# A change to a kernel

A Trainium2 kernel in raw Bass. Each change is traced through the code before it is run; then its result is given, and at the end why.

## The inputs

From the reference program:

~~~python
D_MODEL = 1024
BATCH = 1
SEQ = 1024
DEPTH = 2
GRID_W = 64
CTX_LEN = 256
CHUNK = 64
LN_EPS = 1e-5
GLA_WIDTH = D_MODEL // 2
GLA_HEADS = 4
GLA_DV = GLA_WIDTH // GLA_HEADS
GLA_DK = GLA_DV // 2
GLA_GATE_RANK = 16
GLA_GATE_NORM = 16.0
GLA_SIZES = (GLA_HEADS * GLA_DK, GLA_HEADS * GLA_DK, GLA_WIDTH, GLA_WIDTH, GLA_GATE_RANK, GLA_GATE_RANK)
GLA_COLS = sum(GLA_SIZES)
RWKV_WIDTH = D_MODEL // 2
RWKV_HEAD_DIM = 64
RWKV_HEADS = RWKV_WIDTH // RWKV_HEAD_DIM
RWKV_DECAY_RANK = 64
RWKV_ICLR_RANK = 64
RWKV_DECAY_SCALE = 0.6065306597
RWKV_GN_EPS = 64e-5
RWKV_SIZES = (RWKV_WIDTH, RWKV_WIDTH, RWKV_WIDTH, RWKV_WIDTH, RWKV_DECAY_RANK, RWKV_DECAY_RANK, RWKV_ICLR_RANK, RWKV_ICLR_RANK)
RWKV_COLS = sum(RWKV_SIZES)
EVEN_IN = GLA_COLS + RWKV_COLS
EVEN_OUT = GLA_WIDTH + RWKV_WIDTH
MLSTM_INNER = 2 * D_MODEL
MLSTM_HEADS = 4
MLSTM_DH = MLSTM_INNER // MLSTM_HEADS
QKV_BLOCK = 4
CONV_K = 3
kernel_name = 'hybrid_gla_rwkv7_mlstm_prefix_flow_block'
~~~

The reference program's inputs, by name, type and shape:

~~~text
x: float32 [1, 1024, 1024]
c: float32 [1, 1024]
ctx: float32 [1, 256, 1024]
c_ctx: float32 [1024]
mod_w: float32 [2, 1024, 3072]
mod_b: float32 [2, 3072]
ln_g: float32 [2, 1024]
ln_b: float32 [2, 1024]
e_w_in: float32 [1, 1024, 3872]
e_w_out: float32 [1, 1024, 1024]
gla_wa2_f: float32 [1, 16, 256]
gla_ba_f: float32 [1, 256]
gla_wa2_b: float32 [1, 16, 256]
gla_ba_b: float32 [1, 256]
gla_norm_g: float32 [1, 128]
rwkv_mu: float32 [1, 2304]
rwkv_w0_f: float32 [1, 512]
rwkv_ww2_f: float32 [1, 64, 512]
rwkv_w0_b: float32 [1, 512]
rwkv_ww2_b: float32 [1, 64, 512]
rwkv_a0_f: float32 [1, 512]
rwkv_wa2_f: float32 [1, 64, 512]
rwkv_a0_b: float32 [1, 512]
rwkv_wa2_b: float32 [1, 64, 512]
rwkv_k_k: float32 [1, 512]
rwkv_k_a: float32 [1, 512]
rwkv_r_k: float32 [1, 512]
rwkv_gn_g: float32 [1, 512]
rwkv_gn_b: float32 [1, 512]
o_w_in: float32 [1, 1024, 4096]
o_w_out: float32 [1, 2048, 1024]
ml_conv_w: float32 [1, 3, 3, 1, 2048]
ml_conv_b: float32 [1, 2048]
ml_wq: float32 [1, 512, 4, 4]
ml_wk: float32 [1, 512, 4, 4]
ml_wv: float32 [1, 512, 4, 4]
ml_wi_f: float32 [1, 6144, 4]
ml_bi_f: float32 [1, 4]
ml_wf_f: float32 [1, 6144, 4]
ml_bf_f: float32 [1, 4]
ml_wi_b: float32 [1, 6144, 4]
ml_bi_b: float32 [1, 4]
ml_wf_b: float32 [1, 6144, 4]
ml_bf_b: float32 [1, 4]
ml_norm_g: float32 [1, 2048]
ml_skip: float32 [1, 2048]
~~~

## The kernel

This version passes the check below. Parts that the changes do not touch are left out, as marked.

~~~python
from contextlib import ExitStack, contextmanager
import numpy as np
import concourse.bass as bass
from concourse import mybir
F32 = mybir.dt.float32
F32R = mybir.dt.float32r
I32 = mybir.dt.int32
ALU = mybir.AluOpType
ACT = mybir.ActivationFunctionType
P = 128
D = 1024
CTX = 256
SEQ = 1024
T = CTX + SEQ
# ... lines 15 to 17 left out
CH = 128
NCH = T // CH
CTXCH = CTX // CH
# ... lines 21 to 24 left out
HALF = DEC * CH / 2
# ... lines 26 to 28 left out
RR, RK, RV, RG, RWL, RAL = 1568, 2080, 2592, 3104, 3616, 3744
E_IN = 3872
INNER = 2048
NT1 = INNER // P
# ... lines 33 to 39 stand in the diff
    one = np.float32
    def lr(b):
        return ((p // (2 * b) == f // (2 * b)) & (p % (2 * b) < b) & (f % (2 * b) >= b)).astype(one)
    c = {"ident": np.eye(P, dtype=one), "ones": np.ones((P, P), one)}
    c["side"] = ((p % 4) == np.arange(4)[None]).astype(one)
# ... lines 45 to 52 stand in the diff
    c["eye64"] = ((p % 64) == np.arange(64)[None]).astype(one)
    return c
def const_layout():
    at, n = {}, 0
# ... lines 57 to 63 stand in the diff
    G.count += 1
    return f"{name}_{G.count}"
@contextmanager
def phase(nc, names):
# ... lines 68 to 103 left out
GATE_PIECES = [(2, 512, 256, 0), (3, 0, 512, 256), (3, 512, 256, 768)]
# ... lines 105 to 114 left out
        last = pe.transpose(G.PS[:, bank + i // 4, (i % 4) * P:(i % 4 + 1) * P], modrow[:, i * P:(i + 1) * P], G.c("ident"))
# ... lines 116 to 120 left out
def gate_matmul(pe, G, out, modrow, w, piece):
    g, at, n, _ = GATE_PIECES[piece]
# ... lines 123 to 129 left out
def setup_phase(nc, A, G, xnat):
    with ExitStack() as ctx:
        def sb(n, s):
            return ctx.enter_context(nc.sbuf_tensor(n, s, F32))
# ... lines 134 to 140 left out
        PS = G.PS
        sems = "consts x_in c_in c_ps rows_in zeroed modb_in w0 w1 w2 w3 w4 w5 w6 w7 cols cols_sb cond_sb mod_ps mod_row vec_ps vec_sb gate_ps gate_sb stored"
        with phase(nc, sems) as (block, s):
# ... lines 144 to 164 left out
            def _(act):
# ... lines 166 to 172 left out
                for j, (name, at) in enumerate(PAIR_PARAMS):
                    act.dma_start(rows[j:j + 3 * NPAIR + 1:NPAIR, 0, :],
                                  A.p[name][0, at:at + 512].rearrange("(i n) -> i n", n=P)).then_inc(s["rows_in"], 16)
# ... lines 176 to 181 left out
                one = [A.p["ml_conv_w"][0, t // 3, t % 3, 0] for t in range(9)] + \
# ... lines 183 to 189 left out
            def _(pe):
                pe.wait_ge(s["consts"], 16)
                pe.wait_ge(s["c_in"], 32)
                pe.transpose(PS[:, 6, 0:16], c_rows[:], G.c("ident")[0:16, 0:16]).then_inc(s["c_ps"], 1)
# ... lines 194 to 214 left out
            def _(dve):
# ... lines 216 to 229 left out
                for w in range(2):
                    for j, (_, _, n, at) in enumerate(GATE_PIECES):
                        dve.wait_ge(s["gate_ps"], 3 * w + j + 1)
                        dve.tensor_copy(gate[:, w, at:at + n], PS[:, 4 + j, 0:n]).then_inc(s["gate_sb"], 1)
def modulate_split(nc, G, layer, xnat, hi, lo, full, first_loads, n_first, first_high, first_low):
    PS = G.PS
    jobs = [(k, at, w) for k in range(KT) for at, w in ((0, CTX), (CTX, 512), (CTX + 512, 512))]
    with phase(nc, "w_in small_in turned taken hi_ok lo_dve lo_pool w_hi w_lo") as (block, s):
        def low_part(eng, n):
            k, at, w = jobs[n]
# ... lines 240 to 279 left out
def project_split(pe, PS, bank, wh, wl, hh, hl, pieces, at=0):
# ... lines 281 to 287 left out
def flat(PS, bank, rows=P, n=T):
# ... lines 289 to 301 left out
def shift_mix(dve, step, raw, out, keep, mus, done=None, value=0):
# ... lines 303 to 335 left out
    PS = G.PS
# ... lines 337 to 436 left out
            step = Steps(dve, s["step"])
# ... lines 438 to 447 left out
def project_phase(nc, A, G, xnat, hi, lo, LW, LA):
    win = A.p["e_w_in"][0].rearrange("(k p) n -> p k n", p=P)
    with ExitStack() as ctx:
        def sb(n, s, t=F32):
            return ctx.enter_context(nc.sbuf_tensor(n, s, t))
# ... lines 453 to 471 left out
        more = sb("pair_bufs", [P, 6, T])
# ... lines 473 to 478 left out
        PS = G.PS
# ... lines 480 to 487 left out
        def load_w(sp, n, sem):
            at = TILES0[n][2]
# ... lines 490 to 496 left out
        last = len(TILES0) - 1
        sems = ("w_in0 w_in1 hi_ok lo_ok prod evicted mixed posted stored0 stored1 step consts lr_in k_in r_in v_in "
                "pp_ps by_act by_dve sq_ok c_ok ln_ok root e_ok pl_ok ready0 ready1 rk_ok kh_ok st0 st1 st_pl st_bonus pstep half_ok")
        with phase(nc, sems) as (block, s):
# ... lines 501 to 576 left out
            def _(pe):
                def prep_product(name, p):
                    for i in range(3):
                        x, bank = piece_of(name, p, i)
# ... lines 581 to 618 left out
            def _(act):
# ... lines 620 to 629 left out
                def sigmoids(p, d):
                    if p:
                        act.wait_ge(st[d], 64 * p)
                    for name, dst, j in ((f"w{d}", sg[d], J_W0 + d), (f"a{d}", aa[d], J_A0 + d)):
                        for i in range(3):
                            x, bank = piece_of(name, p, i)
# ... lines 636 to 688 left out
            def _(dve):
                step = Steps(dve, s["step"])
# ... lines 691 to 714 left out
                def prep(n):
# ... lines 716 to 718 left out
                    if k == 0 and p:
                        dve.wait_ge(s["v_in"], 16 * p)
                        for i in range(3):
                            x, bank = piece_of("bonus", p - 1, i)
# ... lines 723 to 725 left out
                    if k == 1:
# ... lines 727 to 734 left out
                        for i in range(3):
                            x, bank = piece_of("ksum", p, i)
# ... lines 737 to 792 left out
def rwkv_units(nc, A, G):
    with ExitStack() as ctx:
        def sb(n, s):
            return ctx.enter_context(nc.sbuf_tensor(n, s, F32))
# ... lines 797 to 800 left out
        U, Ut, tmp = sb("blocks", [P, 32, 32]), sb("blocks_t", [P, 32, 32]), sb("block_tmp", [P, 256])
# ... lines 802 to 806 left out
        S = sb("S_rwkv", [P, 2, NCH, 64])
# ... lines 808 to 810 left out
        PS = G.PS
# ... lines 812 to 821 left out
        def part(c, at, d=0, n=P):
# ... lines 823 to 830 left out
        with phase(nc, sems) as (block, s):
            ld = [s[f"ld{c}"] for c in range(NCH)]
            @block.sync
            def _(sp):
# ... lines 835 to 851 left out
                def blocks_out(n):
                    def back(dst, src, k):
                        sp.dma_start(dst, src[10 * k:10 * k + 10].rearrange("b s t -> s b t")).then_inc(s["x_in"], 16)
                    def away(src, dst, sem):
# ... lines 856 to 916 left out
            def _(pe):
                def scores(m, x, bank):
                    n, c = chunk(m)
                    for d in range(2):
                        for j, y in enumerate((S_AT, S_RT)):
                            for h in range(2):
                                q = slice(64 * h, 64 * h + 64)
                                last = pe.matmul(PS[:, bank + h, (2 * d + j) * P:(2 * d + j + 1) * P],
                                                 part(c, x, d)[q], part(c, y, d)[q], start=True, stop=True)
                    return last
# ... lines 927 to 1083 left out
                def readout(p, i):
                    if i == 0:
                        pe.wait_ge(s["ch_sb"], CHAIN * (p + 1))
                    else:
                        pe.wait_ge(s["rd_sb"], 3 * p + i)
                    for c in range(4 * i, min(4 * i + 4, NCH)):
                        for d in range(2):
                            for h in range(2):
                                q = slice(64 * h, 64 * h + 64)
                                last = pe.matmul(PS[q, 7, (c % 4) * P:(c % 4 + 1) * P], S[q, d, c], QT[q, c, d],
                                                 start=(d == 0), stop=(d == 1))
                    last.then_inc(s["rd_ps"], 1)
# ... lines 1096 to 1165 left out
            def _(act):
# ... lines 1167 to 1192 left out
                def out(m):
# ... lines 1194 to 1197 left out
                    act.activation(Y[:, c * CH:c * CH + CH], PS[:, out_bank(m) + 1, 0:P], ACT.Copy).then_inc(s["out_act"], 1)
# ... lines 1199 to 1204 left out
                def root(p, i):
# ... lines 1206 to 1244 left out
            def _(pool):
# ... lines 1246 to 1250 left out
                pool.memset(S[:], 0.0).then_inc(s["zero"], 1)
# ... lines 1252 to 1267 left out
            def _(dve):
                step = Steps(dve, s["step"])
# ... lines 1270 to 1282 left out
                        last = dve.tensor_tensor(AR[m % 2][:, h].rearrange("p a b c -> p (a b c)"), PS[:, 2 + h, :], G.c("score"), ALU.mult)
# ... lines 1284 to 1307 left out
                def out(m):
# ... lines 1309 to 1315 left out
                    dve.tensor_tensor(GT[:, c], b2[:, 256:384].rearrange("p (d t) -> p d t", d=2),
                                      G.c("eye64")[:, None, :].broadcast_to([P, 2, 64]), ALU.add).then_inc(s["out_dve"], 1)
# ... lines 1318 to 1324 left out
                def readout(p, i):
                    t, w = pieces(i)
                    dve.wait_ge(s["rd_ps"], 3 * p + i + 1)
                    if i == 0:
                        dve.wait_ge(s["out_act"], NCH * (p + 1))
                        if p:
                            dve.wait_ge(s["st"], 16 * p)
                    dve.tensor_tensor(yc[:, t], PS[:, 7, 0:w], Y[:, t], ALU.add).then_inc(s["rd_sb"], 1)
# ... lines 1333 to 1383 left out
                for i in range(3):
                    readout(3, i)
                for i in range(3):
                    mean(3, i)
                for i in range(3):
# ... lines 1389 to 1394 stand in the diff
        def sb(n, s):
            return ctx.enter_context(nc.sbuf_tensor(n, s, F32))
# ... lines 1397 to 1403 stand in the diff
        o, sq = sb("gla_o", [P, 2, T]), sb("gla_sq", [P, T])
        eps = sb("eps_gla", [P, 1])
# ... lines 1406 to 1412 stand in the diff
            w = v[64 * d:64 * d + 64].rearrange("p (n t) -> p n t", t=2 * b)
            return w[:, :, b:] if right else w[:, :, :b]
        def chunks(j):
            c0, m = GLA_GROUPS[j]
# ... lines 1417 to 1422 stand in the diff
            @block.sync
            def _(sp):
                def load_qk(h):
                    for dst, src in ((q, A.gq_d), (k, A.gk_d)):
# ... lines 1427 to 1430 left out
                    sp.dma_start(V[:, h % 2], A.gv_d[:, :, P * h:P * (h + 1)]).then_inc(gv_in[h % 2], 16)
                for h in range(2):
                    load_qk(h)
                for h in range(2):
# ... lines 1435 to 1444 stand in the diff
                    if h + 2 < GLA_HEADS:
                        load_gv(h + 2)
                for i in range(2):
                    sp.wait_ge(stored[i], 32)
            @block.tensor
            def _(pe):
                def gates(h):
                    if h:
                        pe.wait_ge(s["kn_sb"], 3 * h)
                    for i, (off, m) in enumerate(PIECES):
                        if i == 2:
                            pe.wait_ge(s["x_sb"], 3 * h + 1)
# ... lines 1457 to 1490 stand in the diff
                    pe.wait_ge(s["kn_sb"], 3 * h + 3)
                    pe.wait_ge(gv_in[h % 2], 32 * (h // 2 + 1))
                    if h:
                        pe.wait_ge(s["ln_ok"], h)
                    for c in range(NCH):
                        last = pe.matmul(col(c), KN[:, c], V[:, h % 2, c], start=True, stop=True)
                    last.then_inc(s["outer"], 1)
# ... lines 1498 to 1504 stand in the diff
                    last.then_inc(s["o_ps"], 1)
                def variance(h):
                    pe.wait_ge(s["squared"], h + 1)
                    for off, m in PIECES:
                        last = pe.matmul(PS[:, 3 + off // 512, 0:m], G.c("ones"), sq[:, off:off + m], start=True, stop=True)
                    last.then_inc(s["var_ps"], 1)
                gates(0)
                base(0)
# ... lines 1513 to 1531 stand in the diff
                readout(GLA_HEADS - 1)
                variance(GLA_HEADS - 1)
            @block.scalar
            def _(act):
                step = Steps(act, s["act_step"])
                def gate_in(h):
                    if h:
                        act.wait_ge(s["sum_ok"], h)
                    for i, (off, m) in enumerate(PIECES):
                        act.wait_ge(s["x_ps"], 3 * h + i + 1)
                        act.activation(x[:, off:off + m], PS[:, prep_bank(i), 0:m], ACT.Identity, bias=ba[:, h:h + 1]).then_inc(s["x_sb"], 1)
                    act.wait_ge(s["x_sb"], 3 * h + 3)
# ... lines 1544 to 1547 left out
                def exponents(h):
                    act.wait_ge(s["sum_ok"], h + 1)
                    act.activation(kd[:], kd[:], ACT.Exp, scale=1.0 / 16).then_inc(s["kd_ex"], 1)
                    if h >= 2:
                        act.wait_ge(s["o_ps"], h - 1)
                    act.activation(qd[:, h % 2], b[:, h % 2], ACT.Exp, scale=1.0 / 16).then_inc(s["qd_ex"], 1)
                    for d in range(2):
                        r = slice(64 * d, 64 * d + 64)
                        if h >= 2:
                            act.wait_ge(chain[d], (NCH - 1) * (h - 1))
                        act.activation(tot[r, h % 2], b[r, h % 2].rearrange("p (c t) -> p c t", t=CH)[:, :, (CH - 1) * (1 - d)],
                                       ACT.Exp, scale=1.0 / 16).then_inc(s["qd_ex"], 1)
                def natural(h):
                    if h:
                        act.wait_ge(s["outer"], h)
                    for j in range(3):
                        c0, m = GLA_GROUPS[j]
                        act.wait_ge(s["kn_ps"], 3 * h + j + 1)
                        act.activation(KN[:, c0:c0 + m].rearrange("p c n -> p (c n)"), PS[:, prep_bank(j), 0:m * P], ACT.Copy).then_inc(s["kn_sb"], 1)
                def expd(n):
                    e = E[:, n % 3]
                    act.wait_ge(s["dist"], n + 1)
# ... lines 1570 to 1575 stand in the diff
                        act.wait_ge(stored[h % 2], 16 * (h // 2))
                    act.activation(o[:, h % 2], flat(PS, 3), ACT.Copy).then_inc(s["o_sb"], 1)
                    act.wait_ge(s["o_sb"], h + 1)
                    if h:
                        act.wait_ge(s["y_ok"], h)
                    act.activation(sq[:], o[:, h % 2], ACT.Square).then_inc(s["squared"], 1)
                def root(h):
                    act.wait_ge(s["var_ps"], h + 1)
                    act.activation(sq[:], flat(PS, 3), ACT.Ln, scale=1.0 / P, bias=eps[:]).then_inc(s["ln_ok"], 1)
                    act.wait_ge(s["ln_ok"], h + 1)
                    act.activation(sq[:], sq[:], ACT.Exp, scale=-0.5).then_inc(s["root"], 1)
# ... lines 1587 to 1589 left out
                expd(0)
                exponents(0)
                for h in range(GLA_HEADS):
                    for n, b_ in levels(h):
                        lv = n % NLEV
                        if n + 1 < STEPS:
# ... lines 1596 to 1613 stand in the diff
            def _(pool):
                def done(n):
                    return 1 + sum(n > NLEV * h + 6 for h in range(GLA_HEADS - 1))
                def zeros(n):
                    pool.wait_ge(s["q_ok"], n + 1)
                    pool.wait_ge(s["k_ok"], n + 1)
                    if n % NLEV == 6 and n // NLEV + 1 < GLA_HEADS:
                        pool.wait_ge(s["qd_ok"], n // NLEV + 2)
                    for d in range(2):
                        last = pool.memset(half(QL[:, n % 2], LEVELS[n % NLEV], d, d == 1), 0.0)
                    last.then_inc(s["q_zero"], 1)
                def keys(n):
                    h = n // NLEV
                    pool.wait_ge(s["expd"], n + 1)
# ... lines 1628 to 1638 stand in the diff
                    pool.wait_ge(s["kd_ex"], h + 1)
# ... lines 1640 to 1646 stand in the diff
                    pool.tensor_tensor(qd[:, h % 2], qd[:, h % 2], q[:, h % 2], ALU.mult).then_inc(s["qd_ok"], 1)
# ... lines 1648 to 1654 stand in the diff
                        keys(n + 1)
                    if lv == 5 and h + 1 < GLA_HEADS:
                        decayed(h + 1)
            @block.vector
            def _(dve):
                step = Steps(dve, s["step"])
# ... lines 1661 to 1663 left out
                def scan(h, d):
                    r = slice(64 * d, 64 * d + 64)
                    if h >= 2:
                        dve.wait_ge(s["qd_ex"], 3 * (h - 1))
                    c, v = (b[r, h % 2], x[r]) if d == 0 else (b[r, h % 2][:, ::-1], x[r][:, ::-1])
                    step.link(dve.tensor_tensor_scan(c, G.c("keep")[r], v, 0.0, ALU.mult, ALU.add))
                def to_end(h):
                    if h:
                        dve.wait_ge(s["kn_ps"], 3 * h)
                    for d in range(2):
                        r = slice(64 * d, 64 * d + 64)
                        b3 = b[r, h % 2].rearrange("p (c t) -> p c t", t=CH)
                        end = (CH - 1) * (1 - d)
                        last = dve.tensor_tensor(kd[r].rearrange("p (c t) -> p c t", t=CH), b3[:, :, end:end + 1].broadcast_to([64, NCH, CH]), b3,
                                                 ALU.subtract)
                    last.then_inc(s["sum_ok"], 1)
                def dist(n):
                    h, w = n // NLEV, LEVELS[n % NLEV]
                    blocks = b[:, h % 2].rearrange("p (n t) -> p n t", t=2 * w)
                    if n >= 3:
                        dve.wait_ge(s["k_ok"], n - 2)
                        dve.wait_ge(s["q_ok"], n - 2)
                    dve.tensor_tensor(E[:, n % 3].rearrange("p (n t) -> p n t", t=2 * w), blocks,
                                      blocks[:, :, w:w + 1].broadcast_to([P, T // (2 * w), 2 * w]), ALU.subtract).then_inc(s["dist"], 1)
                def query(n):
                    h = n // NLEV
                    dve.wait_ge(s["expd"], n + 1)
# ... lines 1691 to 1717 stand in the diff
                        dve.wait_ge(s["qd_ex"], 3 * h + 3)
                        if h:
                            dve.wait_ge(s["o_ps"], h)
                        else:
                            dve.wait_ge(s["zero"], 2)
                    for n in range(first, end):
                        for d in range(2):
                            r = slice(64 * d, 64 * d + 64)
                            c, c1 = ORDER[d][n], ORDER[d][n + 1]
                            if n:
                                dve.wait_ge(chain[d], (NCH - 1) * h + n)
                            dve.scalar_tensor_tensor(S[r, c1], S[r, c], tot[r, h % 2, c:c + 1], PS[r, 3 + c // 4, (c % 4) * P:(c % 4 + 1) * P],
                                                     ALU.mult, ALU.add).then_inc(chain[d], 1)
                def finish(h):
                    dve.wait_ge(s["root"], h + 1)
                    step.link(dve.scalar_tensor_tensor(o[:, h % 2], o[:, h % 2], G.vc[:, V_GNG:V_GNG + 1], sq[:], ALU.mult, ALU.mult))
                    dve.wait_ge(gv_in[h % 2], 32 * (h // 2 + 1))
                    dve.tensor_tensor(o[:, h % 2], o[:, h % 2], sG[:, h % 2], ALU.mult).then_inc(s["y_ok"], 1)
                dve.memset(eps[:], EPS_LN).then_inc(s["eps_ok"], 1)
                for d in range(2):
                    dve.memset(S[64 * d:64 * d + 64, ORDER[d][0]], 0.0).then_inc(s["zero"], 1)
                log_sum(0)
                for d in range(2):
                    scan(0, d)
                dist(0)
                to_end(0)
                diagonal(0)
                for h in range(GLA_HEADS):
                    for n, b_ in levels(h):
# ... lines 1747 to 1771 stand in the diff
YRING = 3
def out_phase(nc, A, G, layer, yT_d, w_out, n_k, tiles, x_of, xnew, store, extra=None):
    with ExitStack() as ctx:
        def sb(n, s, t=F32):
            return ctx.enter_context(nc.sbuf_tensor(f"{n}{layer}", s, t))
# ... lines 1777 to 1787 left out
        PS = G.PS
        groups = OUT_GROUPS[layer]
        starts = [sum(groups[:g]) for g in range(len(groups))]
        sems = ("y_in0 y_in1 y_in2 w_in0 w_in1 wh_ok wl_ok yh_ok yl_ok yl_late row_in x_in0 x_in1 x_in2 used taken summed mean_ok root added "
# ... lines 1792 to 1796 left out
        with phase(nc, sems) as (block, s):
# ... lines 1798 to 1810 left out
            def _(sp):
# ... lines 1812 to 1818 left out
                def finish(n):
                    sp.wait_ge(s["added"], n + 1)
                    sp.dma_start(store(tiles[n]), xnew[:, n % ring]).then_inc(stored[n % 2], 16)
                    if n + 3 < len(tiles):
                        sp.wait_ge(s["summed"], n + 1)
                        sp.dma_start(x[:, n % 3], x_of(tiles[n + 3])).then_inc(x_in[n % 3], 16)
                for g in range(len(groups)):
                    for k in range(n_k):
# ... lines 1827 to 1832 left out
                        if g == 0 and k == 3:
                            sp.dma_start(gate[:], A.gates_d[2 * layer:2 * layer + n_gate].rearrange("g p n -> p g n")).then_inc(s["row_in"], 16)
                            for i, v in enumerate(("ln_g", "ln_b")):
                                sp.dma_start(ln[:, i], A.p[v][layer:layer + 1, :].broadcast_to([P, D])).then_inc(s["row_in"], 16)
# ... lines 1837 to 1870 left out
            def _(dve):
                step = Steps(dve, s["step"])
# ... lines 1873 to 1882 left out
                def norm(n):
# ... lines 1884 to 1891 left out
                    dve.wait_ge(s["root"], n + 1)
# ... lines 1893 to 1910 left out
            def _(act):
                def high(g, k):
                    i = g * n_k + k
                    m = groups[g] * P
                    if g == 0:
                        act.wait_ge(w_in[k % 2], 16 * (k // 2 + 1))
                        act.activation(wh[:, k], w[:, k % 2], ACT.Copy).then_inc(s["wh_ok"], 1)
# ... lines 1918 to 1921 left out
                    act.activation(yh[:, i % YRING, 0:m], y[:, i % YRING, 0:m], ACT.Copy).then_inc(s["yh_ok"], 1)
                def root(n):
# ... lines 1924 to 1926 left out
                    act.activation(rstd[:, n % 2, 0:1], mv[:, n % 2, 1:2], ACT.Sqrt, bias=eps[:]).then_inc(s["root"], 1)
# ... lines 1928 to 1954 left out
        def sb(n, s, t=F32):
            return ctx.enter_context(nc.sbuf_tensor(n, s, t))
# ... lines 1957 to 1971 left out
        PS = G.PS
# ... lines 1973 to 2129 left out
                step = Steps(dve, s["step"])
# ... lines 2131 to 2179 left out
def mlstm_heads(nc, A, G, B):
# ... lines 2181 to 2186 left out
    with ExitStack() as ctx:
        def sb(n, s, t=F32):
            return ctx.enter_context(nc.sbuf_tensor(n, s, t))
# ... lines 2190 to 2204 left out
        PS = G.PS
# ... lines 2206 to 2213 left out
        with phase(nc, sems) as (block, s):
# ... lines 2215 to 2274 left out
            def _(pe):
# ... lines 2276 to 2283 left out
                def scores(n, turns):
                    i = n % TQ
                    if i == 0:
                        pe.wait_ge(s["q_in"], 16 * (n // TQ + 1))
                        pe.wait_ge(s["k_in"], 64 * (n // TQ + 1))
                    if i == TQ - 1:
                        pe.wait_ge(s["q_last_in"], 16 * (n // TQ + 1))
                    for g, (j0, m) in enumerate(groups):
                        x = 3 * n + g
                        if x >= 4:
                            pe.wait_ge(s["weighted"], x - 3)
                        if turns:
                            pe.wait_ge(s["y_half"], 4 * (turns - 1) + x % 4 + 1)
                        for j in range(j0, j0 + m):
                            for kt in range(4):
                                last = pe.matmul(PS[:, 4 + x % 4, (j - j0) * P:(j - j0 + 1) * P], K[:, kt, j * P:(j + 1) * P],
                                                 Q[:, kt, i * P:(i + 1) * P], start=(kt == 0), stop=(kt == 3))
                        last.then_inc(s["scored"], 1)
# ... lines 2302 to 2343 left out
            def _(act):
                gstep = Steps(act, s["gact_step"])
                def root(h, half):
# ... lines 2347 to 2408 left out
            def _(dve):
                step = Steps(dve, s["step"])
                gstep = Steps(dve, s["gstep"])
                def gates():
                    dve.wait_ge(s["bias_in"], 64)
                    dve.wait_ge(s["rows_in"], 128)
                    dve.wait_ge(s["rows_in2"], 128)
                    gstep.publish(dve.tensor_scalar(gx, graw, bias[:], None, ALU.add), s["x_ok"], 1)
                    dve.wait_ge(s["l_ok"], 1)
                    gstep.link(dve.scalar_tensor_tensor(gl, gx, 0.0, gl, ALU.min, ALU.subtract))
                    for d in range(2):
                        r, f = slice(64 * d, 64 * d + 4), slice(64 * d + 32, 64 * d + 36)
                        def scan(out, in0, in1, first, op0, op1):
                            for lo, hi, prev in ((0, CTX, None), (CTX, T, CTX - 1 if d == 0 else 0)):
                                ini = first if prev is None else out[:, prev:prev + 1]
                                v = [z[:, lo:hi] if d == 0 else z[:, lo:hi][:, ::-1] for z in (out, in0, in1)]
                                gstep.link(dve.tensor_tensor_scan(v[0], v[1], v[2], ini, op0, op1))
                        gstep.link(dve.tensor_copy(gm[r], gl[f]))
                        scan(gF[r], unit[r], gm[r], 0.0, ALU.mult, ALU.add)
                        gstep.link(dve.tensor_tensor(ga[r], gx[r], gF[r], ALU.subtract))
                        scan(gM[r], ga[r], ga[r], -3e38, ALU.max, ALU.max)
                        gstep.link(dve.scalar_tensor_tensor(gm[r], gF[r], -1.0, gM[r], ALU.mult, ALU.subtract))
                    gstep.publish(dve.tensor_scalar(gM, gM, -1.0, None, ALU.mult), s["rows_ok"], 1)
                def gate_columns():
                    for bank in range(5):
                        dve.wait_ge(s["gturned"], bank + 1)
                        for j in range(2):
# ... lines 2436 to 2438 left out
                            c0 = (4 * bank + ks[0]) % NCH
# ... lines 2440 to 2523 left out
                def finish(h, half):
                    t = slice(4 * P * half, 4 * P * (half + 1))
                    dve.wait_ge(s["skip_in"], 16 * (h + 1))
                    for kt in range(4):
                        dve.wait_ge(s["y_half"], 8 * h + 4 * half + kt + 1)
                        dve.tensor_tensor(sx[:, kt, t], sx[:, kt, t], sz[:, kt, t], ALU.mult).then_inc(s["y_ok"], 1)
# ... lines 2530 to 2573 left out
def build(nc, inputs, out):
# ... lines 2575 to 2590 left out
    at, ends = const_layout()
    with ExitStack() as ctx:
        def sb(n, s):
            return ctx.enter_context(nc.sbuf_tensor(n, s, F32))
        G = Names()
        G.count = 0
        G.PS = ctx.enter_context(nc.psum_tensor("PS", [P, 8, 512], F32))
        G.ends = ends
        G.cst = sb("cst", [P, ends[0]])
# ... lines 2600 to 2606 left out
        G.c = const
        G.vc = sb("vc", [P, P])
        G.modc = sb("modc", [P, 2, 16, 2])
        B = Names()
        B.gates = sb("gates1", [P, LRT])
# ... lines 2612 to 2679 left out
~~~

## The check

Each version is built for the chip and then run in the instruction-level simulator with its race detector on. The run must end, and the outputs must be finite and agree with the reference within bounds. A version can fail by a data race, a semaphore race, a deadlock, NaN or inf, wrong values, a read of memory that it has not written, or a refusal by the build. The simulator fills memory that was never written with NaN and refuses most reads of bytes that still belong to an earlier tile.

## Change 1, to the kernel above

~~~diff
--- before.py
+++ after.py
@@ -33,7 +33,8 @@
 HEADS1 = 4
 DH = 512
 ORDER = [list(range(NCH)), list(range(CTXCH - 1, -1, -1)) + list(range(NCH - 1, CTXCH - 1, -1))]
-LEVELS = [1, 2, 4, 8, 16, 32, 64]
+LEVELS = [64, 32, 16, 8, 4, 2, 1]
+FINE = [16, 8, 4, 2, 1]
 def constants():
     p = np.arange(P)[:, None]
     f = np.arange(P)[None, :]
@@ -45,8 +46,9 @@
     c["neg"] = np.concatenate([np.where(f >= p, 0, -BIG), np.where(f <= p, 0, -BIG)], 1).astype(one)
     c["pick"] = np.concatenate([np.broadcast_to(p % 32 == 0, (P, P)), np.broadcast_to(p % 32 == 1, (P, P))], 1).astype(one)
     c["block4"] = ((p // 4) == (f // 4)).astype(one)
-    for b in LEVELS:
-        c[f"parted{b}"] = lr(b) + lr(b).T
+    for b in FINE:
+        c[f"parted{b}"] = np.tile((lr(b) + lr(b).T)[:32, :32], (4, 1))
+    c["diag32"] = ((p % 32) == np.arange(32)[None]).astype(one)
     c["keep"] = np.broadcast_to((np.arange(T) % CH != 0).astype(one), (P, T))
     c["score"] = np.concatenate([(f > p), (f >= p), (f < p), (f <= p)], 1).astype(one)
     c["heads"] = ((p // 64) == (f // 64)).astype(one)
@@ -57,7 +59,7 @@
     for k, v in constants().items():
         at[k] = (n, n + v.shape[1])
         n += v.shape[1]
-    return at, [at["parted1"][0], at["score"][0], n]
+    return at, [at["parted16"][0], at["score"][0], n]
 class Names:
     pass
 def fresh(G, name):
@@ -1389,6 +1391,7 @@
                     final(3, i)
 GLA_HEADS = 4
 NLEV = len(LEVELS)
+NF = len(FINE)
 GLA_GROUPS = [(0, 4), (4, 4), (8, 2)]
 def gla_units(nc, A, G):
     with ExitStack() as ctx:
@@ -1397,7 +1400,8 @@
         wa2, lg, ba = G.wa2, G.lg, G.vc[:, V_GBA:V_GBA + GLA_HEADS]
         q, k, b, qd = sb("gla_q", [P, 2, T]), sb("gla_k", [P, 2, T]), sb("gla_b", [P, 2, T]), sb("gla_qd", [P, 2, T])
         sG, V = sb("gla_sG", [P, 2, T]), sb("gla_V", [P, 2, NCH, P])
-        AT, KN, S = sb("gla_A", [P, 2, NCH, P]), sb("gla_KN", [P, NCH, P]), sb("S_gla", [P, NCH, P])
+        AT, BL = sb("gla_A", [P, 2, NCH, P]), sb("gla_blocks", [P, 2, NCH, 32])
+        KN, S = sb("gla_KN", [P, NCH, P]), sb("S_gla", [P, NCH, P])
         tot = sb("gla_tot", [P, 2, NCH])
         x, l, kd = sb("gla_x", [P, T]), sb("gla_l", [P, T]), sb("gla_kd", [P, T])
         E, QL, KL = sb("lev_e", [P, 3, T]), sb("lev_q", [P, 2, T]), sb("lev_k", [P, 2, T])
@@ -1406,7 +1410,7 @@
         PS = G.PS
         STEPS = GLA_HEADS * NLEV
         sems = ("zero eps_ok qk_in0 qk_in1 gv_in0 gv_in1 x_ps x_sb gate_ok log_ok sum_ok qd_ex kd_ex qd_ok kd_ok base_ps base_sb kn_ps kn_sb "
-                "dist away expd q_ok q_zero k_ok scored merged outer chain0 chain1 o_ps o_sb squared var_ps ln_ok root y_ok stored0 stored1 step act_step")
+                "dist away expd q_ok q_zero k_ok scored far_sb near_sb merged blk_sb outer chain0 chain1 o_ps o_sb squared var_ps ln_ok root y_ok stored0 stored1 step act_step")
         def levels(h):
             return [(h * NLEV + lv, b) for lv, b in enumerate(LEVELS)]
         def half(v, b, d, right):
@@ -1417,6 +1421,12 @@
             return range(c0, c0 + m)
         def prep_bank(i):
             return 6 + i % 2
+        def fine(n):
+            return NF * (n // NLEV) + max(0, n % NLEV - 2)
+        def bank(n):
+            return (n % NLEV + 1) % 2
+        def in_block(k):
+            return slice(32 * k, 32 * k + 32)
         with phase(nc, sems) as (block, s):
             stored = [s["stored0"], s["stored1"]]
             qk_in, gv_in, chain = [s["qk_in0"], s["qk_in1"]], [s["gv_in0"], s["gv_in1"]], [s["chain0"], s["chain1"]]
@@ -1435,10 +1445,10 @@
                     load_gv(h)
                 for h in range(GLA_HEADS):
                     if h + 2 < GLA_HEADS:
-                        sp.wait_ge(s["scored"], 3 * NLEV * (h + 1))
+                        sp.wait_ge(s["scored"], NLEV * (h + 1))
                         sp.wait_ge(s["qd_ok"], h + 1)
                         sp.wait_ge(s["kd_ok"], h + 1)
-                        sp.wait_ge(s["base_ps"], 3 * (h + 1))
+                        sp.wait_ge(s["base_ps"], h + 1)
                         load_qk(h + 2)
                     sp.wait_ge(s["y_ok"], h + 1)
                     sp.dma_start(A.yT_d[h], o[:, h % 2]).then_inc(stored[h % 2], 16)
@@ -1457,34 +1467,64 @@
                         pe.matmul(PS[:, prep_bank(i), 0:m], wa2[:, h], lg[:, off:off + m], start=True, stop=True).then_inc(s["x_ps"], 1)
                 def base(h):
                     pe.wait_ge(qk_in[h % 2], 64 * (h // 2 + 1))
-                    for j in range(3):
-                        if j < 2:
-                            pe.wait_ge(s["x_sb"], 3 * h + 3)
-                        else:
-                            pe.wait_ge(s["base_sb"], 3 * h + 1)
-                        for i, c in enumerate(chunks(j)):
-                            t = slice(c * CH, c * CH + CH)
-                            last = pe.matmul(PS[:, prep_bank(j), i * P:(i + 1) * P], k[:, h % 2, t], q[:, h % 2, t], start=True, stop=True)
-                        last.then_inc(s["base_ps"], 1)
+                    pe.wait_ge(s["x_sb"], 3 * h + 3)
+                    for c in range(NCH):
+                        for r in range(4):
+                            t = slice(c * CH + 32 * r, c * CH + 32 * r + 32)
+                            last = pe.matmul(PS[in_block(r), prep_bank(1), 32 * c:32 * c + 32], k[:, h % 2, t], q[:, h % 2, t], start=True, stop=True)
+                    last.then_inc(s["base_ps"], 1)
                 def turn(h):
                     pe.wait_ge(s["kd_ok"], h + 1)
-                    pe.wait_ge(s["base_sb"], 3 * h + 3)
+                    pe.wait_ge(s["base_sb"], h + 1)
                     for j in range(3):
                         if j == 2:
                             pe.wait_ge(s["kn_sb"], 3 * h + 1)
                         for i, c in enumerate(chunks(j)):
                             last = pe.transpose(PS[:, prep_bank(j), i * P:(i + 1) * P], kd[:, c * CH:(c + 1) * CH], G.c("ident"))
                         last.then_inc(s["kn_ps"], 1)
+                def far(n):
+                    h = n // NLEV
+                    pe.wait_ge(s["q_ok"], n + 1)
+                    pe.wait_ge(s["k_ok"], n + 1)
+                    if h:
+                        pe.wait_ge(s["far_sb"], h)
+                        pe.wait_ge(s["merged"], fine(n))
+                    for c in range(NCH):
+                        out = PS[:, 2, 64 * c:64 * c + 64] if c < 8 else PS[:, 1, 384 + 64 * (c - 8):448 + 64 * (c - 8)]
+                        for d in range(2):
+                            r = slice(64 * d, 64 * d + 64)
+                            keys, queries = c * CH + 64 * d, c * CH + 64 * (1 - d)
+                            last = pe.matmul(out[r], KL[r, n % 2, keys:keys + 64], QL[r, n % 2, queries:queries + 64], start=True, stop=True)
+                    last.then_inc(s["scored"], 1)
+                def near(n):
+                    h = n // NLEV
+                    pe.wait_ge(s["q_ok"], n + 1)
+                    pe.wait_ge(s["k_ok"], n + 1)
+                    if h:
+                        pe.wait_ge(s["merged"], fine(n) - 1)
+                    for c in range(NCH):
+                        for u in range(2):
+                            for d in range(2):
+                                r = slice(64 * d, 64 * d + 64)
+                                keys, queries = c * CH + 64 * u + 32 * d, c * CH + 64 * u + 32 * (1 - d)
+                                last = pe.matmul(PS[in_block(2 * u + d), bank(n), 32 * c:32 * c + 32], KL[r, n % 2, keys:keys + 32],
+                                                 QL[r, n % 2, queries:queries + 32], start=True, stop=True)
+                    last.then_inc(s["scored"], 1)
                 def scores(n):
-                    pe.wait_ge(s["q_zero"], n + 1)
+                    h, lv = n // NLEV, n % NLEV
+                    pe.wait_ge(s["q_zero"], fine(n) + 1)
                     pe.wait_ge(s["k_ok"], n + 1)
-                    for j in range(3):
-                        if n:
-                            pe.wait_ge(s["merged"], 3 * (n - 1) + j + 1)
-                        for i, c in enumerate(chunks(j)):
-                            t = slice(c * CH, c * CH + CH)
-                            last = pe.matmul(PS[:, j, i * P:(i + 1) * P], KL[:, n % 2, t], QL[:, n % 2, t], start=True, stop=True)
-                        last.then_inc(s["scored"], 1)
+                    if lv == 2:
+                        pe.wait_ge(s["far_sb"], h + 1)
+                    if lv == 3:
+                        pe.wait_ge(s["near_sb"], h + 1)
+                    if lv > 3:
+                        pe.wait_ge(s["merged"], fine(n) - 1)
+                    for c in range(NCH):
+                        for r in range(4):
+                            t = slice(c * CH + 32 * r, c * CH + 32 * r + 32)
+                            last = pe.matmul(PS[in_block(r), bank(n), 32 * c:32 * c + 32], KL[:, n % 2, t], QL[:, n % 2, t], start=True, stop=True)
+                    last.then_inc(s["scored"], 1)
                 def col(c):
                     return PS[:, 3 + c // 4, (c % 4) * P:(c % 4 + 1) * P]
                 def outer(h):
@@ -1498,7 +1538,9 @@
                 def readout(h):
                     for d in range(2):
                         pe.wait_ge(chain[d], (NCH - 1) * (h + 1))
-                    pe.wait_ge(s["merged"], 3 * NLEV * (h + 1))
+                    pe.wait_ge(s["far_sb"], h + 1)
+                    pe.wait_ge(s["near_sb"], h + 1)
+                    pe.wait_ge(s["blk_sb"], h + 1)
                     for c in range(NCH):
                         pe.matmul(col(c), V[:, h % 2, c], AT[:, h % 2, c], start=True, stop=False)
                         last = pe.matmul(col(c), S[:, c], qd[:, h % 2, c * CH:c * CH + CH], start=False, stop=True)
@@ -1513,19 +1555,20 @@
                 for h in range(GLA_HEADS):
                     for n, b in levels(h):
                         lv = n % NLEV
-                        scores(n)
+                        (far, near, scores)[min(lv, 2)](n)
                         if h == 0 and lv == 1:
                             turn(0)
-                        if lv == 0 and h:
-                            readout(h - 1)
-                        if lv == 1 and h + 1 < GLA_HEADS:
-                            gates(h + 1)
-                        if lv == 2:
+                        if lv == 1:
+                            if h + 1 < GLA_HEADS:
+                                gates(h + 1)
+                            if h:
+                                readout(h - 1)
+                        if lv == 3:
                             if h:
                                 variance(h - 1)
                             if h + 1 < GLA_HEADS:
                                 base(h + 1)
-                        if lv == 4:
+                        if lv == 5:
                             outer(h)
                         if lv == 6 and h + 1 < GLA_HEADS:
                             turn(h + 1)
@@ -1570,6 +1613,26 @@
                     act.activation(e, e, ACT.Abs).then_inc(s["away"], 1)
                     act.wait_ge(s["away"], n + 1)
                     act.activation(e, e, ACT.Exp, scale=-1.0 / 16).then_inc(s["expd"], 1)
+                def far(h):
+                    act.wait_ge(s["scored"], NLEV * h + 1)
+                    if h >= 2:
+                        act.wait_ge(s["o_ps"], h - 1)
+                    for d in range(2):
+                        r, t = slice(64 * d, 64 * d + 64), slice(64 * (1 - d), 64 * (1 - d) + 64)
+                        act.activation(AT[r, h % 2, 0:8, t], PS[r, 2, :].rearrange("p (c t) -> p c t", t=64), ACT.Copy)
+                        last = act.activation(AT[r, h % 2, 8:NCH, t], PS[r, 1, 384:512].rearrange("p (c t) -> p c t", t=64), ACT.Copy)
+                    last.then_inc(s["far_sb"], 1)
+                def near(h):
+                    act.wait_ge(s["scored"], NLEV * h + 2)
+                    for k in range(4):
+                        last = act.activation(AT[in_block(k), h % 2, :, in_block(k ^ 1)],
+                                              PS[in_block(k), bank(NLEV * h + 1), 0:32 * NCH].rearrange("p (c t) -> p c t", t=32), ACT.Copy)
+                    last.then_inc(s["near_sb"], 1)
+                def blocks(h):
+                    act.wait_ge(s["merged"], NF * (h + 1))
+                    for k in range(4):
+                        last = act.activation(AT[in_block(k), h % 2, :, in_block(k)], BL[in_block(k), h % 2], ACT.Copy)
+                    last.then_inc(s["blk_sb"], 1)
                 def evict(h):
                     act.wait_ge(s["o_ps"], h + 1)
                     if h >= 2:
@@ -1596,18 +1659,24 @@
                             expd(n + 1)
                         if h == 0 and lv == 1:
                             natural(0)
+                        if lv == 0 and h:
+                            blocks(h - 1)
                         if lv == 1:
-                            if h:
-                                evict(h - 1)
                             if h + 1 < GLA_HEADS:
                                 gate_in(h + 1)
                                 log_gate(h + 1)
-                        if lv == 3 and h:
+                            far(h)
+                        if lv == 2:
+                            near(h)
+                            if h:
+                                evict(h - 1)
+                        if lv == 4 and h:
                             root(h - 1)
                         if lv == 5 and h + 1 < GLA_HEADS:
                             exponents(h + 1)
                         if lv == 6 and h + 1 < GLA_HEADS:
                             natural(h + 1)
+                blocks(GLA_HEADS - 1)
                 evict(GLA_HEADS - 1)
                 root(GLA_HEADS - 1)
             @block.gpsimd
@@ -1628,11 +1697,13 @@
                     if n % NLEV == 0:
                         pool.wait_ge(qk_in[h % 2], 64 * (h // 2 + 1))
                     if n:
-                        pool.wait_ge(s["q_zero"], n)
+                        pool.wait_ge(s["k_ok"], n)
+                    if fine(n):
+                        pool.wait_ge(s["q_zero"], fine(n))
                     if n >= 1 and done(n):
                         pool.wait_ge(s["qd_ok"], done(n))
                     if n >= 2:
-                        pool.wait_ge(s["scored"], 3 * (n - 1))
+                        pool.wait_ge(s["scored"], n - 1)
                     pool.tensor_tensor(KL[:, n % 2], E[:, n % 3], k[:, h % 2], ALU.mult).then_inc(s["k_ok"], 1)
                 def decayed(h):
                     pool.wait_ge(qk_in[h % 2], 64 * (h // 2 + 1))
@@ -1640,7 +1711,7 @@
                     if h:
                         pool.wait_ge(s["k_ok"], NLEV * (h - 1) + 7)
                     else:
-                        pool.wait_ge(s["q_zero"], 1)
+                        pool.wait_ge(s["k_ok"], 1)
                     pool.tensor_tensor(kd[:], kd[:], k[:, h % 2], ALU.mult).then_inc(s["kd_ok"], 1)
                     pool.wait_ge(s["qd_ex"], 3 * h + 1)
                     pool.wait_ge(s["kd_ok"], h + 1)
@@ -1648,7 +1719,8 @@
                 keys(0)
                 for n in range(STEPS):
                     h, lv = n // NLEV, n % NLEV
-                    zeros(n)
+                    if lv >= 2:
+                        zeros(n)
                     if n == 0:
                         decayed(0)
                     if n + 1 < STEPS:
@@ -1691,27 +1763,23 @@
                     if n % NLEV == 0:
                         dve.wait_ge(qk_in[h % 2], 64 * (h // 2 + 1))
                     if n >= 2:
-                        dve.wait_ge(s["scored"], 3 * (n - 1))
+                        dve.wait_ge(s["scored"], n - 1)
                     dve.tensor_tensor(QL[:, n % 2], E[:, n % 3], q[:, h % 2], ALU.mult).then_inc(s["q_ok"], 1)
                 def merge(n):
                     h, w = n // NLEV, LEVELS[n % NLEV]
-                    for j in range(3):
-                        c0, m = GLA_GROUPS[j]
-                        dve.wait_ge(s["scored"], 3 * n + j + 1)
-                        if n % NLEV:
-                            dve.wait_ge(s["merged"], 3 * (n - 1) + j + 1)
-                        elif j == 0:
-                            dve.wait_ge(s["base_sb"], 3 * (h + 1))
-                        dve.copy_predicated(AT[:, h % 2, c0:c0 + m], G.c(f"parted{w}").bitcast(I32)[:, None, :].broadcast_to([P, m, P]),
-                                            PS[:, j, 0:m * P].rearrange("p (c t) -> p c t", t=P)).then_inc(s["merged"], 1)
+                    dve.wait_ge(s["scored"], n + 1)
+                    if n % NLEV == 2:
+                        dve.wait_ge(s["base_sb"], h + 1)
+                    else:
+                        dve.wait_ge(s["merged"], fine(n))
+                    dve.copy_predicated(BL[:, h % 2], G.c(f"parted{w}").bitcast(I32)[:, None, :].broadcast_to([P, NCH, 32]),
+                                        PS[:, bank(n), 0:32 * NCH].rearrange("p (c t) -> p c t", t=32)).then_inc(s["merged"], 1)
                 def diagonal(h):
                     if h >= 2:
-                        dve.wait_ge(s["o_ps"], h - 1)
-                    for j in range(3):
-                        c0, m = GLA_GROUPS[j]
-                        dve.wait_ge(s["base_ps"], 3 * h + j + 1)
-                        dve.tensor_tensor(AT[:, h % 2, c0:c0 + m], PS[:, prep_bank(j), 0:m * P].rearrange("p (c t) -> p c t", t=P),
-                                          G.c("ident")[:, None, :].broadcast_to([P, m, P]), ALU.mult).then_inc(s["base_sb"], 1)
+                        dve.wait_ge(s["blk_sb"], h - 1)
+                    dve.wait_ge(s["base_ps"], h + 1)
+                    dve.tensor_tensor(BL[:, h % 2], PS[:, prep_bank(1), 0:32 * NCH].rearrange("p (c t) -> p c t", t=32),
+                                      G.c("diag32")[:, None, :].broadcast_to([P, NCH, 32]), ALU.mult).then_inc(s["base_sb"], 1)
                 def states(h, first, end):
                     if first == 0:
                         dve.wait_ge(s["outer"], h + 1)
@@ -1747,25 +1815,24 @@
                         lv = n % NLEV
                         if n + 1 < STEPS:
                             dist(n + 1)
-                        if n:
+                        query(n)
+                        if n and (n - 1) % NLEV >= 2:
                             merge(n - 1)
-                        query(n)
                         more = h + 1 < GLA_HEADS
+                        if lv == 0 and h:
+                            states(h - 1, 5, NCH - 1)
                         if lv == 2 and more:
                             log_sum(h + 1)
                             scan(h + 1, 0)
                         if lv == 3 and more:
+                            scan(h + 1, 1)
                             diagonal(h + 1)
-                            scan(h + 1, 1)
-                        if lv == 4:
-                            if more:
-                                to_end(h + 1)
-                            if h:
-                                finish(h - 1)
-                        if lv == 5:
-                            states(h, 0, 5)
+                        if lv == 4 and more:
+                            to_end(h + 1)
+                        if lv == 5 and h:
+                            finish(h - 1)
                         if lv == 6:
-                            states(h, 5, NCH - 1)
+                            states(h, 0, 5 if more else NCH - 1)
                 merge(STEPS - 1)
                 finish(GLA_HEADS - 1)
 OUT_GROUPS = [(4, 4, 2), (4, 2, 2)]
~~~

### Trace

1. Diff, in order.
   - LEVELS is reversed to 64..1; FINE is 16..1.
   - `parted` masks shrink to 32 columns, `diag32` is new, and `ends[0]` starts at `parted16`.
   - New BL is [P,2,10,32]; new semaphores are far_sb, near_sb and blk_sb; new helpers are `fine`, `bank` and `in_block`.
   - SP: thresholds for scored and base_ps drop the factor 3.
   - PE: `base` writes 32×32 blocks to bank 7; `far` writes bank 2 and bank 1 columns 384:512; `near` and `scores` use banks 0/1. readout, variance, base and outer move.
   - ACT: `far`, `near` and `blocks` copy into AT; evict and root move.
   - Pool: zeros only for lv>=2; k_ok waits replace q_zero waits.
   - DVE: merge and diagonal work on BL; query comes before merge; states, scan 1 and finish move.

2. Constants. `lr(b)[:32,:32]` tiled four times gives rows p%32, correct because 2b<=32 for every FINE value. Dict order puts parted16 first, then the other masks, `diag32`, keep and score. The three segments stay contiguous, with diag32 in the same segment as the masks. Masks shrink from 3584 B to 640+128 B, and BL adds 2·10·32·4 = 2560 B, so the total does not grow.

3. Does the AT coverage equal the old masks? At level 64, d=0 takes keys c·128+0..63 and queries +64..127, output partitions 0:64, copied to t=64:128. d=1 takes keys 64..127 and queries 0..63, output partitions 64:128, to t=0:64. At level 32, (u,d) takes key block 2u+d and query block 2u+1-d, and ACT stores block k into columns k^1. Levels 16..1 and the diagonal fill block (k,k). Every 128×128 element is therefore written. Each direction contracts only its own 64 rows, so the unzeroed half of QL is never used by far or near. For lv>=2 the full contraction still needs zeroing, and `scores` waits q_zero `fine(n)+1`: n=2 gives 1, n=9 gives 6, n=27 gives 20, exactly the number of zeros calls by then.

4. Operand legality. far has K=64, M=64 at tiles (0,0) and (64,64). near has K=64, M=32 with row 0 or 64 and output partitions 0/32/64/96. base has K=128, M=32. The Trainium skill's TensorE page allows tile positions at 0/32/64/96 following the operands' start partitions. Could two row tiles hit one bank × quadrant? near sends d=0 to quadrants 0 and 2, d=1 to 1 and 3; far sends d=0 to 0-1 and d=1 to 2-3. No quadrant is shared by row tiles. Bank widths: 8·64=512, 384+128=512, 10·32=320; none crosses a bank. Every score matmul is start and stop, so cleared bits harm no open group.

5. PSUM reuse, banks 0-2. `bank`: lv1→0, 2→1, 3→0, 4→1, 5→0, 6→1.
   - lv2 waits far_sb h+1, so ACT has left bank 1. lv3 waits near_sb h+1 for bank 0.
   - lv4 waits merged 5h+1 (merge lv2 done, bank 1); lv5 waits 5h+2 (lv3, bank 0); lv6 waits 5h+3 (lv4, bank 1).
   - Next far: merged 5h covers lv6 in bank 1, and far_sb h covers bank 2. Next near: `fine(n)-1` = 5h-1 covers lv5 in bank 0.
   DVE reading bank 1 beside ACT reading bank 0 in `near` is not the same bank.

6. Bank 7. base(h+1) waits x_sb 3h+6, after gate_in has read banks 6 and 7. turn(h+1) waits base_sb h+2 before writing bank 7. gates(h+1) waits kn_sb 3h+3. The omitted wait on bank 6 for turn is supplied by base's x_sb wait earlier in the PE stream.

7. BL and AT reuse. diagonal(h+1) overwrites the slot of h-1 after `blk_sb` h, which is blocks(h-1). merge lv2 waits base_sb h+1; lv3 waits merged 5h+1, and so on. blocks(h) waits merged 5(h+1): 5, 10, 15, 20. ACT far(h) waits o_ps h-1 before slot h%2; near and blocks follow on strict-FIFO ACT. readout waits far_sb, near_sb and blk_sb, so PE sees all writers.

8. QL, KL, E and qd. query(n) and keys(n) wait scored n-1, the completed reader n-2. far and near wait q_ok and k_ok n+1. E slot n%3 is freed by k_ok and q_ok n-2. Does dropping zeros at lv0/1 lose readout's ordering on qd? keys(n) waits `qd_ok >= done(n)`: keys(1) gives 1, keys(21) gives 4, and PE waits k_ok of those steps. The order survives. decayed(0) waits k_ok 1; decayed(h+1) runs after keys(7h+6), count 7h+7, matching its wait.

9. Banks 3-5 and S. readout(h-1) waits chain 9h, and states(h-1,5,9) now runs at lv0 of h. variance waits squared h. outer(h) waits ln_ok h. states(h,0,5) waits outer h+1, o_ps h and qd_ex 3h+3. The continuation at n=5 waits chain 9h+5. The last head runs states(3,0,9) at lv6. exponents(h+1) waits chain 9h before replacing tot, and o_ps h before replacing qd.

10. Could the new order deadlock? Head boundary n=7: DVE does dist(8), query(7), merge(6), states(0,5,9). query(7) needs expd 8, issued by ACT at n=6. merge(6) needs scored 7, already issued by PE. Then PE far(7) gets merged 5, and ACT blocks(0) runs after expd(8). PE near(8) needs query(8), whose expd precedes blocks. gates(2) needs kn_sb 6 and x_sb from gate_in(2), which ACT issues before far(1). readout(0) needs blk_sb 1 and chain 9, both earlier.
    ACT near(1) then evict(0) gets o_ps 1; PE variance(0) at lv3 gets squared 1 with no DVE dependency; base(2) follows, releasing diagonal(2). ACT root(0) at lv4 releases outer(1) and finish(0) at lv5; to_end(2) at lv4 releases exponents(2), then decayed(2), then turn(2). No cycle appears.

11. Middle and last trips. At n=17 (h=2, lv3), query(17) needs scored 16 and expd 18; expd 18 is issued before evict(1). evict(1) needs y_ok 1, given by finish(0) at n=12. SP loads head 3 after y_ok 1 and scored 14, ahead of base(3) at n=17. At the tail, merge(27) gives merged 20, blocks(3) gives blk_sb 4, readout(3), evict(3), variance(3), root(3), finish(3).

12. DVE reorder: scan(h+1,1) now precedes diagonal; scans use `step.link` and write b, not BL. to_end still follows both scans at lv4. SP reload of q/k waits scored 7(h+1), base_ps h+1, kd_ok and qd_ok h+1, covering every reader.

13. Weighing. No uncovered access, miscounted threshold or cycle was found. The riskiest new access is ACT `far` reading bank 1 columns 384:512 beside PE's lv2 scores in bank 1, closed by `pe.wait_ge(s["far_sb"], h + 1)`. The remaining doubt is a builder rule on small output tiles and the left-out constant loader. The forecast is a pass.

Verdict before the run: it passes the check (chance of passing: 85 in 100).

### Result

The version passed the check. It also gave the right result on a Trainium2 chip.

## Why change 1 passed

A near version failed with a data race:

~~~text
PsumBankConflict: PSUM bank conflict (core 0): Activation READ(PS) and the earlier PE WRITE(PS) both use PSUM bank 1, partitions 0-31, and nothing orders them: the earlier instruction is PE instruction #6202 and engine Activation is only synchronized with PE instructions through #6165.
Prior Instruction I-11974 :  PE Matmult out=[dt.float32@PS_set+800:[[4096, 32], [1, 32]]] in=[dt.float32@lev_q_set+1152:[[2560, 128], [1, 32]], dt.float32@lev_k_set+1152:[[2560, 128], [1, 32]]] start_tensor_calc=True stop_tensor_calc=True tile_size=(128, 32) tile_position=(0, 0) 
[cut]
~~~

From that version to this one:

~~~diff
--- before.py
+++ after.py
@@ -1489,4 +1489,5 @@
                     if h:
                         pe.wait_ge(s["far_sb"], h)
+                        pe.wait_ge(s["merged"], fine(n))
                     for c in range(NCH):
                         out = PS[:, 2, 64 * c:64 * c + 64] if c < 8 else PS[:, 1, 384 + 64 * (c - 8):448 + 64 * (c - 8)]
@@ -1514,6 +1515,6 @@
                     pe.wait_ge(s["q_zero"], fine(n) + 1)
                     pe.wait_ge(s["k_ok"], n + 1)
-                    if lv == 2 and h:
-                        pe.wait_ge(s["merged"], fine(n))
+                    if lv == 2:
+                        pe.wait_ge(s["far_sb"], h + 1)
                     if lv == 3:
                         pe.wait_ge(s["near_sb"], h + 1)
~~~

Bank 1 is the easiest place to break. In `far`, PE puts chunks 8 and 9 in bank 1, columns 384:512, and ACT's `far(h)` copies them to AT. The level-2 `scores` then write bank 1, columns 0:320. The columns are disjoint, but the message counts a conflict by bank and partitions, and the Trainium skill's PSUM page says disjoint columns still collide. `pe.wait_ge(s["far_sb"], h + 1)` holds those writes back until ACT has read.

The near version had only a `merged` wait there, and only `if lv == 2 and h`. Its message names a PE write at `PS_set+800`: bank 1, column 288, chunk 9, block 0, with 128 contraction rows and `lev_q` slot 0. That fits `scores(2)` of the first head. There, `gate_in(1)` syncs ACT to the last matmul of `gates(1)`, likely #6165. The chunk 9, block 0 write is the 37th matmul of `scores`, which gives #6202. The ACT read is then likely `far(0)`.

The other added line, `pe.wait_ge(s["merged"], fine(n))` in `far`, waits for 5h merges, so DVE has left bank 1 after the previous head's level 6. No run shown fails for lack of that line alone.

The trace in hindsight. Step 5 decided it: "lv2 waits far_sb h+1, so ACT has left bank 1", with the counts 5h and 5h-1 for the next head, all of which recount correctly. Step 13 named the very access that failed in the near version.

Step 1 is false in "k_ok waits replace q_zero waits": only `decayed` replaces one; `keys` gains the `k_ok` wait and keeps `pool.wait_ge(s["q_zero"], fine(n))`. Nothing later rests on it.

Step 4 separated row tiles by quadrant. The PSUM page measures a collision of row tiles within one bank × quadrant, but its clean runs on different quadrants pair two different engines, and AWS's quoted text there speaks of the whole bank. The run and the chip result settle step 13's doubts about small output tiles and the left-out constant loader for this version.

To carry over. When a PSUM bank is shared by one engine's pending read and the next matmul group, check for a wait on that read before the group's first write, in the first head as well, even if the columns are disjoint.
